# A change to a kernel

A Trainium2 kernel in raw Bass. Each change is traced through the code before it is run; then its result is given, and at the end why.

## The inputs

From the reference program:

~~~python
D_MODEL = 1024
BATCH = 1
SEQ = 512
DEPTH = 1
ROPE_THETA = 500000.0
EPS = 1e-6
Q_BLOCK = 128
NEG = -1e30
MLA_HEADS = 8
MLA_NOPE = 64
MLA_ROPE = 32
MLA_QK = MLA_NOPE + MLA_ROPE
MLA_V = 64
MLA_Q_LORA = 768
MLA_KV_LORA = 256
NSA_HEADS = 8
NSA_KV_GROUPS = 2
NSA_REP = NSA_HEADS // NSA_KV_GROUPS
NSA_HEAD = 64
NSA_ROT = NSA_HEAD // 4
CMP_LEN = 32
CMP_STRIDE = 16
CMP_HIDDEN = 256
SEL_LEN = 64
SEL_TOP = 8
SEL_Q_BLOCK = 64
WINDOW = 256
N_NSA_BRANCH = 3
FORCE_BONUS = 1e4
KV_W = NSA_KV_GROUPS * NSA_HEAD
N_BRANCH = 2
D_FF = -(-8 * D_MODEL // (3 * 256)) * 256
N_MOD = 6
IN_SIZES = (MLA_Q_LORA, MLA_KV_LORA, MLA_ROPE, NSA_HEADS * NSA_HEAD,
            KV_W, KV_W, KV_W, KV_W, KV_W, KV_W,
            NSA_HEADS * N_NSA_BRANCH, D_MODEL, D_MODEL)
D_IN = sum(IN_SIZES)
DEPTH_2 = 2
HEAD_DIM = 64
N_HEADS = D_MODEL // HEAD_DIM
N_HEADS_A = N_HEADS // 4
N_HEADS_B = N_HEADS // 4
N_HEADS_C = N_HEADS - N_HEADS_A - N_HEADS_B
WIDTH_A = N_HEADS_A * HEAD_DIM
def setup_inputs(seed=0):
    out = dict(first_inputs(seed))
    for name, value in second_inputs(seed + 1).items():
        if name != "x":
            out[name + "_2"] = value
    return out
def setup_inputs(seed=0):
    import zlib
    import numpy as np
    out = dict(_drawn_inputs(seed))
    spreads = {}
    factors = {'norm1_gain': 8.0,
     'mla_q_a_gain': 8.0,
     'mla_kv_a_gain': 8.0,
     'mla_q_gain': 8.0,
     'mla_k_gain': 8.0,
     'nsa_q_gain': 8.0,
     'nsa_kc_gain': 8.0,
     'nsa_ks_gain': 8.0,
     'nsa_kw_gain': 8.0,
     'cmp_pos_k': 8.0,
     'cmp_w1_k': 3.048,
     'cmp_w2_k': 3.172,
     'cmp_pos_v': 4.097,
     'norm2_gain': 7.092,
     'g_mix_2': 2.992,
     'lambda_k1_2': 4.108,
     'lambda_q2_2': 2.84,
     'g_diff_2': 42.848,
     'g_ffn_2': 7.945,
     'conv_b_2': 15.498,
     'g_final_2': 22.924}
    for name, (base, spread) in spreads.items():
        noise = np.random.default_rng([zlib.crc32(name.encode()), seed]).standard_normal(out[name].shape)
        drawn = base * np.exp(spread * noise) if base else spread * noise
        out[name] = __import__('jax').numpy.asarray(drawn.astype(out[name].dtype))
    for name, factor in factors.items():
        out[name] = (out[name] * factor).astype(out[name].dtype)
    return out
~~~

## The kernel

This version passes the check below. Parts that the changes do not touch are left out, as marked.

~~~python
import math
from contextlib import ExitStack
import numpy as np
import concourse.bass as bass
from concourse import mybir
D_MODEL, SEQ = 1024, 512
P = 128
KD = D_MODEL // P
TT = SEQ // P
LAYERS = 2
MLA_HEADS, MLA_NOPE, MLA_ROPE, MLA_V = 8, 64, 32, 64
MLA_QK = MLA_NOPE + MLA_ROPE
Q_LORA, KV_LORA = 768, 256
HEADS, GROUPS, HD = 8, 2, 64
REP = HEADS // GROUPS
# ... lines 16 to 38 left out
HALVED = N_UP - 4
OPERAND = {"M1": "A11", "M5": "S1", "M4": "A22", "M6": "S2", "M2": "A12", "M3": "S4", "M7": "S3"}
RING = 8
class Products:
    def __init__(self, n_slabs):
        self.order = []
        for n in range(n_slabs + 1):
            if n < n_slabs:
                self.order += [("M1", n), ("M5", n)]
            if n > 0:
                self.order.append(("M4", n - 1))
            if n < n_slabs - 1:
                self.order += [("M6", n), ("M2", n), ("M3", n), ("M7", n)]
            if n == n_slabs - 1:
                self.order += [("M6", n), ("M3", n), ("M7", n), ("M2", n)]
        self.at = {p: j for j, p in enumerate(self.order)}
        total = len(self.order)
        self.slot = [j % RING for j in range(total - 4)] + [4, 5, 6, 7]
        self.before, held = [], {}
# ... lines 58 to 60 left out
        self.after = {before: j for j, before in enumerate(self.before) if before is not None}
        self.free = [max(held[0], held[1]), max(held[2], held[3])]
        self.done, self.pool_low, self.dve_low = [], [], []
        done = pool = vec = 0
        for what, _ in self.order:
            done += what != "M4"
            vec += OPERAND[what] in ("S1", "S4")
            pool += OPERAND[what] in ("A11", "S2", "A12", "S3")
            self.done.append(done)
            self.pool_low.append(pool)
            self.dve_low.append(vec)
PRODUCTS = Products(HALVED)
# ... lines 73 to 95 left out
def build(nc, xT_d, slabs_d, ada_d, c_d, cols_d, rows_d, consts_d, strips_d, pos_d, cpos_d,
# ... lines 97 to 101 left out
    with ctx:
# ... lines 103 to 127 left out
        def at(name, offset, shape, dt=f32):
# ... lines 129 to 213 left out
        w_sums = [s_low[:, 0], s_low[:, 1]] + [aux[:, 1, 512 * i:512 * i + 512].rearrange("p (k f) -> p k f", k=4)
# ... lines 215 to 232 left out
        PS = ctx.enter_context(nc.psum_tensor("PS", [P, 8, 512], f32))
# ... lines 234 to 266 left out
        hi_done, slab_split, slab_used = sem("hi_done"), sem("slab_split"), sem("slab_used")
        zero_ready = sem("zero_ready")
        ada_loaded = [sem("ada_loaded0"), sem("ada_loaded1")]
        ada_used = sem("ada_used")
        arrived = {"pe": sem("pe_arrived"), "act": sem("act_arrived"), "dve": sem("dve_arrived")}
        x_ready, sq_ready, mean_ready, root_ready = sem("x_ready"), sem("sq_ready"), sem("mean_ready"), sem("root_ready")
        pair_ready = sem("pair_ready")
        part_ready, part_hi, part_low = sem("part_ready"), sem("part_hi"), sem("part_low")
        banks_drained, bank_done, bank_free = sem("banks_drained"), sem("bank_done"), sem("bank_free")
        act_low_ready, rotated, lam_summed = sem("act_low_ready"), sem("rotated"), sem("lam_summed")
        diff_sq, diff_sum, diff_root, diff_ready = sem("diff_sq"), sem("diff_sum"), sem("diff_root"), sem("diff_ready")
        up_drained, up_first = sem("up_drained"), sem("up_first")
        silu_ready, prod_ready, act_hi_ready = sem("silu_ready"), sem("prod_ready"), sem("act_hi_ready")
        gain_hi, gain_low = sem("gain_hi"), sem("gain_low")
        tok_sum, tok_root, tok_inv = sem("tok_sum"), sem("tok_root"), sem("tok_inv")
        conv_started, conv_ready = sem("conv_started"), sem("conv_ready")
        heads_sq, heads_sum, heads_root = sem("heads_sq"), sem("heads_sum"), sem("heads_root")
        latents_sq, latents_sum, latents_root = sem("latents_sq"), sem("latents_sum"), sem("latents_root")
        angles_ready, trig_ready = sem("angles_ready"), sem("trig_ready")
        stage_ready = sem("stage_ready")
        cmp_turned, cmp_act, cmp_dve, flat_ready = sem("cmp_turned"), sem("cmp_act"), sem("cmp_dve"), sem("flat_ready")
        cmp_hidden, hidden_ready = sem("cmp_hidden"), sem("hidden_ready")
        hidden_turned, hid_copied = sem("hidden_turned"), sem("hid_copied")
        cmp_out, cmp_taken, ck_root, ck_ready = sem("cmp_out"), sem("cmp_taken"), sem("ck_root"), sem("ck_ready")
        q_ready, ks_ready, kw_ready, sig_ready = sem("q_ready"), sem("ks_ready"), sem("kw_ready"), sem("sig_ready")
        nsa_turned, nsa_act, nsa_dve = sem("nsa_turned"), sem("nsa_act"), sem("nsa_dve")
        ck_turned, ckk_ready = sem("ck_turned"), sem("ckk_ready")
        c_scored, c_masked, c_shifted, c_probs = sem("c_scored"), sem("c_masked"), sem("c_shifted"), sem("c_probs")
        c_turned, c_copied_act, c_copied_dve = sem("c_turned"), sem("c_copied_act"), sem("c_copied_dve")
        c_valued, c_taken_act, c_taken_dve = sem("c_valued"), sem("c_taken_act"), sem("c_taken_dve")
        c_summed, latents_ready = sem("c_summed"), sem("latents_ready")
        latents_inv = sem("latents_inv")
        q_taken_act, q_taken_dve = sem("q_taken_act"), sem("q_taken_dve")
        kv_done, kv_taken = sem("kv_done"), sem("kv_taken")
        mla_sq, mla_sum, mla_root, mla_inv = sem("mla_sq"), sem("mla_sum"), sem("mla_root"), sem("mla_inv")
        mla_q_ready, mla_k_ready = sem("mla_q_ready"), sem("mla_k_ready")
        mla_turned, mla_act, mla_dve = sem("mla_turned"), sem("mla_act"), sem("mla_dve")
        attended, combined = sem("attended"), sem("combined")
        lam_ready = sem("lam_ready")
        early_hi, early_low, up_scaled = sem("early_hi"), sem("early_low"), sem("up_scaled")
        last_taken_act, last_taken_dve = sem("last_taken_act"), sem("last_taken_dve")
        turned = sem("turned")
        turned_act, turned_dve = sem("turned_act"), sem("turned_dve")
        scores_ready, scores_masked, probs_ready = sem("scores_ready"), sem("scores_masked"), sem("probs_ready")
        probsT_ready, copied_act, copied_dve = sem("probsT_ready"), sem("copied_act"), sem("copied_dve")
        pv_done, out_used = sem("pv_done"), sem("out_used")
        x_shifted = sem("x_shifted")
        plain_first, plain_silu, plain_done = sem("plain_first"), sem("plain_silu"), sem("plain_done")
        w_summed, op_hi, op_pool_low, op_dve_low = sem("w_summed"), sem("op_hi"), sem("op_pool_low"), sem("op_dve_low")
        op_used, snapped = sem("op_used"), sem("snapped")
        c11_taken, c12_taken, c21_taken, c22_taken = (sem("c11_taken"), sem("c12_taken"), sem("c21_taken"),
                                                      sem("c22_taken"))
        gates_silu, pair_done, b_hi_ready, b_low_ready = (sem("gates_silu"), sem("pair_done"), sem("b_hi_ready"),
                                                          sem("b_low_ready"))
        stored = sem("stored")
        UP0 = N_IN + N_TAIL + N_QB + N_KVB + N_GATE + N_OM + N_ON + N_WOUT
        HALVED0 = UP0 + N_UP - HALVED
        F_HALVED = N_UP - HALVED
# ... lines 325 to 335 stand in the diff
            return raw[:, (HALVED0 + n) % 2, :].rearrange("p (k f) -> p k f", k=KD)
        def halves_of(n):
            return g_all[:, n // 2 % 2] if n % 2 == 0 else a_all[:, F_HALVED + n - 1:F_HALVED + n + 1, :]
        block = ctx.enter_context(nc.Block())
        @block.sync
        def _(sp):
            def load_first_ada(k):
                for u in (0, 1):
                    sp.dma_start(first_row(k, u), ada_d[KD * u + k]).then_inc(ada_first_loaded[k], 16)
            def load_slab(slot, n):
                src = slabs_d[n] if isinstance(n, int) else slabs_d[ds(n, 1)].rearrange("o p f -> (o p) f")
                sp.dma_start(raw[:, slot, :], src).then_inc(slab_loaded[slot], 16)
            def load_ada(slot, n, home):
                sp.dma_start(home[:, slot, :], ada_d[n]).then_inc(ada_loaded[slot], 16)
            def row_column(name):
                a = ROWS[name][0]
                return rows_d[a:a + MLA_NOPE].rearrange("(p o) -> p o", o=1)
            sp.dma_start(crow[:], c_d.partition_broadcast(P)).then_inc(crow_loaded, 16)
            sp.dma_start(xT[:], xT_d).then_inc(x_loaded, 16)
            for dst, src in ((consts[:], consts_d), (cols[:], cols_d)):
                sp.dma_start(dst, src).then_inc(const_loaded, 16)
            for k in (0, 1, 2):
                load_first_ada(k)
            load_slab(0, 2)
            for k in (3, 4):
                load_first_ada(k)
            load_slab(1, 3)
            for k in (5, 6, 7):
                load_first_ada(k)
            for dst, src in ((rows[:], rows_d.partition_broadcast(P)), (strip2[:], strips_d[0]),
                             (posi[:, 0:2 * TT], pos_d), (posi[0:N_CMP, TT * 2:TT * 2 + 1], cpos_d),
                             (posi[N_CMP:N_PAIR, TT * 2:TT * 2 + 1], cpos_d),
                             (q_cols[0:MLA_NOPE, 0:1], row_column("mla_q")),
                             (q_cols[0:MLA_NOPE, 1:2], row_column("mla_k")),
                             (cmpp[:], cmpp_d), (cmpw2[:], cmpw2_d)):
                sp.dma_start(dst, src).then_inc(rest_loaded, 16)
            def two_slabs(i):
                for s in (0, 1):
                    sp.wait_ge(slab_split, 2 * i + (s - 1))
                    load_slab(s, 2 * i + s)
            def some_ada(o, part, home, first=None, ks=range(KD)):
                for k in ks:
                    if o + k >= 2:
                        sp.wait_ge(ada_used, o + k - 1)
                    if first and k < 2:
                        sp.wait_ge(*first)
                    load_ada(k % 2, KD * part + k, home)
            for s in (0, 1):
                sp.wait_ge(slab_split, s + 1)
                load_slab(s, s)
            gates0 = (N_IN + N_TAIL + N_QB + N_KVB) // 2
            with sp.Fori(2, gates0) as i:
                two_slabs(i)
            two_slabs(gates0)
            two_slabs(gates0 + 1)
            some_ada(0, 3, ada_late, first=(mla_q_ready, 1))
            some_ada(KD, 2, aux, first=(attended, 1), ks=range(4))
            gates2 = 2 * gates0 + 4
# ... lines 394 to 415 left out
        def _(pool):
# ... lines 417 to 422 left out
            def split(slot, n, nth, first=False, piece=SLAB, size=SLAB):
# ... lines 424 to 431 left out
                for c in cuts:
                    low = nc.gpsimd.tensor_tensor(w_lo[:, slot, c], raw[:, slot, c], w_hi[:, slot, c].bitcast(f32),
                                                  ALU.subtract)
                low.then_inc(slab_split, 1)
            def halved_low():
                for j, (what, n) in enumerate(PRODUCTS.order):
                    name = OPERAND[what]
                    if name in ("S1", "S4"):
                        continue
                    if name == "A22":
                        pool.wait_ge(w_summed, 4 * n + 4)
                    pool.wait_ge(op_hi, j + 1)
                    nc.gpsimd.tensor_tensor(ring_slot(w_lo, j), operand(j), ring_slot(w_hi, j).bitcast(f32), ALU.subtract
                                            ).then_inc(slab_split if name == "A22" else op_pool_low, 1)
                own.skipped += HALVED + 1
            def split_first(n):
                pool.wait_ge(slab_loaded[n], 16)
                cuts = [slice(a, a + PIECE) for a in range(0, SLAB, PIECE)]
                def low(j):
                    pool.wait_ge(piece_hi, 4 * n + j + 1)
                    nc.gpsimd.tensor_tensor(w_lo[:, n, cuts[j]], raw[:, n, cuts[j]], w_hi[:, n, cuts[j]].bitcast(f32),
                                            ALU.subtract).then_inc(piece_split, 1)
# ... lines 454 to 466 left out
            def rotate(x, tmp, n):
# ... lines 468 to 478 left out
                nc.gpsimd.tensor_tensor(x1, a, b, ALU.subtract)
# ... lines 480 to 528 left out
            for n in [mlp0] + [mlp0 + N_UP + N_DOWN + layer * PER_LAYER + first for layer in range(LAYERS)
# ... lines 530 to 534 left out
                if n == mlp0:
                    for k in (n + 2, n + 3):
                        pool.wait_ge(hi_done, k + 1)
                        nc.gpsimd.tensor_tensor(w_lo[:, k % 2, :], raw[:, k % 2, :], w_hi[:, k % 2, :].bitcast(f32),
                                                ALU.subtract).then_inc(slab_split, 1)
                    halved_low()
                    at = HALVED0 + HALVED
                    pool.wait_ge(op_hi, len(PRODUCTS.order) + 2)
                    for u in (0, 1):
                        cut = slice(512 * u, 512 * u + 512)
                        if u:
                            pool.wait_ge(op_dve_low, PRODUCTS.dve_low[-1] + 1)
                        low = nc.gpsimd.tensor_tensor(w_lo[:, 0, cut], raw[:, 0, cut], w_hi[:, 0, cut].bitcast(f32),
                                                      ALU.subtract)
# ... lines 549 to 726 left out
        def _(pe):
# ... lines 728 to 874 left out
                    for s in (1, 2):
                        one((par + s) % 2, 2 * i + (base + s), 4 * i + 2 * s, False, False)
                for s in (N_DOWN - 2, N_DOWN - 1):
                    if s == N_DOWN - 1:
                        pe.wait_ge(act_low_ready, at_.ffn)
                    one((par + s) % 2, base + s, 2 * s, False, s == N_DOWN - 1)
                at_.slab += N_DOWN
            def project_halves(t):
                base, par = at_.slab, at_.slab % 2
                def bank_ready(b):
                    if b > 3:
                        pe.wait_ge(c11_taken, HALVED)
                    elif b > 1:
                        pe.wait_ge(c12_taken, HALVED if b == 2 + (HALVED - 1) % 2 else HALVED - 1)
                    else:
                        pe.wait_ge(c21_taken, HALVED if b == (HALVED - 1) % 2 else HALVED - 1)
                for s in range(N_DOWN):
                    pe.wait_ge(slab_split, base + s + 1)
                    if s == 0:
                        pe.wait_ge(b_low_ready, 2)
                    slab_features((par + s) % 2, 2, 1024, lambda k: b_hi[:, 2 * s + k, :], lambda k: b_lo[:, 2 * s + k, :],
                                  lambda b: b, s == 0, s == N_DOWN - 1,
                                  ready=(lambda k: pe.wait_ge(b_low_ready, 2 * s + k + 1)) if s else None,
                                  bank_ready=bank_ready if s == 0 else None,
                                  order=(4, 6, 7, 0, 2, 3, 5, 1) if s == 0 else range(KD) if s == N_DOWN - 1 else None,
                                  banks_signal=s == N_DOWN - 1)
                at_.slab += N_DOWN
            def up_halves():
                ready = part_waits()
                for half in (0, 1):
                    for u in (0, 1):
                        n = at_.slab + 2 * half + u
                        feature_slab_fill(n % 2, 2 * half + u, n, f_hi, f_lo, ready if half == u == 0 else None,
                                          plain_first)
                f4 = {"11": (0, 0), "12": (0, 256), "21": (4, 0), "22": (4, 256)}
                def moving(what, k):
                    if what in ("M1", "M2", "M3"):
                        k0, q0 = f4[{"M1": "11", "M2": "21", "M3": "22"}[what]]
                        return (f_hi[:, k0 + k, q0:q0 + 256], f_lo[:, k0 + k, q0:q0 + 256])
                    i = {"M5": 0, "M6": 1, "M7": 2, "M4": 3}[what]
                    return xs_hi[i][:, k, :], xs_lo[i][:, k, :]
                for j, (what, n) in enumerate(PRODUCTS.order):
                    if what == "M4":
                        pe.wait_ge(slab_split, HALVED0 + n + 1)
                        pe.wait_ge(c22_taken, n + 1)
                    elif what in ("M5", "M3"):
                        pe.wait_ge(op_dve_low, PRODUCTS.dve_low[j])
                    else:
                        pe.wait_ge(op_pool_low, PRODUCTS.pool_low[j])
                    if n == 0 and what in ("M5", "M6", "M7", "M4"):
                        pe.wait_ge(part_low, at_.part + {"M5": 1, "M6": 3, "M7": 2, "M4": 4}[what])
                    if what == "M1":
                        if n < 2:
                            pe.wait_ge(plain_done, n + 1)
                        if n >= 2:
                            pe.wait_ge(c21_taken, n - 1)
                    if what == "M5":
                        if n < 2:
                            pe.wait_ge(plain_done, n + 1)
# ... lines 934 to 946 stand in the diff
                        first = what in ("M1", "M5", "M2") and k == 0
                        nc.tensor.matmul(out, wh[:, k, :], xh, start=first, stop=False, skip_group_check=True)
                        nc.tensor.matmul(out, wh[:, k, :], xl, start=False, stop=False, skip_group_check=True)
                        last = nc.tensor.matmul(out, wl[:, k, :], xh, start=False, stop=k == 3, skip_group_check=True)
                    last.then_inc(slab_used if what == "M4" else op_used, 1)
                at_.part += 4
                at_.slab += N_UP
            def feature_slab_fill(slot, quarter, n, hi, lo, ready=None, first_signal=None, bank_ready=None):
                pe.wait_ge(slab_split, n + 1)
                slab_features(slot, 8, 256, lambda k: hi[:, k, :], lambda k: lo[:, k, :],
                              lambda b: 2 * quarter + b, True, True, ready=ready, bank_ready=bank_ready,
                              order=(0, 1) if first_signal and not ready else None, first_signal=first_signal)
            def gates():
                ready, par = part_waits(), at_.slab % 2
                for q in range(4):
                    if q >= 2:
                        pe.wait_ge(turned_dve, at_.turn_d - (2 if q == 2 else 0))
                    feature_slab_fill((par + q) % 2, q, at_.slab + q, g_hi, g_lo, ready if q == 0 else None)
                for q in range(4):
                    pe.wait_ge(banks_drained, at_.drain + q + 1)
                    feature_slab_fill((par + q) % 2, q, at_.slab + 4 + q, g_hi, g_lo)
                at_.slab += N_GATE
                at_.drain += N_GATE
            def early_pair(base, layer):
                def bank_free_of(b):
                    if b == 0:
                        pe.wait_ge(pair_ready, at_.pairs + 1)
                    else:
                        pe.wait_ge(x_ready, at_.x + 2)
                feature_slab_fill(base % 2, 0, base, u_hi, u_lo,
                                  lambda k: pe.wait_ge(early_low, KD * layer + k + 1), up_first, bank_free_of)
                squares_mean(t3, 4)
                at_.x += KD
                feature_slab_fill((base + 1) % 2, 1, base + 1, u_hi, u_lo, None, up_first)
            def ffn_up(early=None):
                base, par, drained = at_.slab, at_.slab % 2, at_.ffn
                ready = part_waits()
                def pair(i, half, guarded):
                    for u in (0, 1):
                        if guarded:
                            pe.wait_ge(act_low_ready, 4 * i + (drained + 2 * half - 2))
                        feature_slab_fill((par + u) % 2, 2 * half + u, 4 * i + (base + 2 * half + u), f_hi, f_lo,
                                          ready if not guarded and half == u == 0 else None, up_first)
                if early is None:
                    pair(0, 0, False)
                    pair(0, 1, False)
                else:
                    early_pair(base, early)
                    for u in (0, 1):
                        feature_slab_fill((par + u) % 2, 2 + u, base + 2 + u, f_hi, f_lo, ready if u == 0 else None,
                                          up_first)
                with pe.Fori(1, FB // 4) as i:
                    pair(i, 0, True)
                    pair(i, 1, True)
                pair(FB // 4, 0, True)
                at_.slab += N_UP
                at_.ffn += FB
            def turn(items, split=False, bank0=0, ready=None):
                counts = None if split else turned_counts(items)
# ... lines 1006 to 1370 left out
        def _(act):
# ... lines 1372 to 1622 left out
            at_.slab = N_IN + N_TAIL
            at_.slab += N_QB + N_KVB
            high_parts(t2, g_hi, mod[:, 0:KD])
            turn_split_high(om_splits, bank0=4)
            for q in range(N_GATE):
                act.wait_ge(slab_used, at_.slab + q + 1)
                A(gate[:, 2 * q:2 * q + 2, :], PS[:, 2 * (q % 4):2 * (q % 4) + 2, :],
                  ACT.Sigmoid).then_inc(banks_drained, 1)
            turn_split_high(on_splits)
            for k in range(KD):
                act.wait_ge(part_ready, at_.part + k + 1)
                A(m_hi[:, k, :], PS[:, k, :] if k < 2 else mrg[:, k, :], ACT.Copy).then_inc(part_hi, 1)
            at_.part += KD
            at_.slab += N_GATE + N_OM + N_ON + N_WOUT
            def early_parts(t, gain):
                A(small[:, 8:9], eps_c, ACT.Sqrt)
                for k in range(KD):
                    act.wait_ge(x_ready, at_.x + k + 1)
                    A(PS[:, k, :] if k in (0, 2, 4) else t[:, k, :], xT[:, k, :], ACT.Square).then_inc(sq_ready, 1)
                    A(u_hi[:, k, :], xT[:, k, :], ACT.Copy, scale=gain[:, k:k + 1]).then_inc(early_hi, 1)
                at_.x += KD
                at_.norms += 1
                act.wait_ge(mean_ready, at_.norms)
                at_.roots += 1
                A(t[:, KD, :], PS[:, 4, :], ACT.Sqrt, bias=eps_c).then_inc(root_ready, 1)
                high_parts(t, f_hi)
            def mlp_halves():
                shift = mod[:, 3 * KD:4 * KD]
                norm(t3, f_hi, shift)
                for k in range(KD):
                    act.wait_ge(part_low, at_.part - KD + k + 1)
                    A(t3[:, k, :], t3[:, k, :], ACT.Identity, bias=shift[:, k:k + 1]).then_inc(x_shifted, 1)
                def whole_high(n):
                    act.wait_ge(slab_loaded[n % 2], 16 * (n // 2) + 16)
                    act.wait_ge(slab_split, n)
                    act.wait_ge(slab_used, n - 1)
                    A(w_hi[:, n % 2, :], raw[:, n % 2, :], ACT.Copy).then_inc(hi_done, 1)
                whole_high(HALVED0 - 2)
                for n, i in enumerate((0, 2, 1, 3)):
                    act.wait_ge(part_ready, at_.part + n + 1)
                    A(xs_hi[i][:], x_sums[i][:], ACT.Copy).then_inc(part_hi, 1)
                at_.part += 4
                def plain(f):
                    half, b = divmod(f, 2)
                    if b == 0:
                        act.wait_ge(plain_first, 2 * half + 1)
                    else:
                        act.wait_ge(slab_used, at_.slab + 2 * half + 1)
                    if f > 0:
                        act.wait_ge(plain_done, f)
                    A(g_one[:], PS[:, 4 * half + b, :], ACT.Silu).then_inc(plain_silu, 1)
                def high(j):
                    what, n = PRODUCTS.order[j]
                    name = OPERAND[what]
                    before = PRODUCTS.before[j]
                    if before is None:
                        act.wait_ge(slab_used, HALVED0 - 1 + j // 4)
                    elif PRODUCTS.order[before][0] == "M4":
                        act.wait_ge(slab_used, HALVED0 + PRODUCTS.order[before][1] + 1)
                    else:
                        act.wait_ge(op_used, PRODUCTS.done[before])
                    if name[0] == "S":
                        act.wait_ge(w_summed, 4 * n + {"S1": 1, "S3": 2, "S2": 3, "S4": 4}[name])
                    else:
                        act.wait_ge(slab_loaded[(HALVED0 + n) % 2], 16 * ((HALVED0 + n) // 2) + 16)
                    A(ring_slot(w_hi, j), operand(j), ACT.Copy).then_inc(op_hi, 1)
                def b_high(f):
                    if f < F_HALVED:
                        act.wait_ge(plain_done, f + 1)
                    else:
                        act.wait_ge(pair_done, HALVED // 2 if f > 15 else (f - F_HALVED) // 2 + 1)
                    A(b_hi[:, f, :], a_all[:, f, :], ACT.Copy).then_inc(b_hi_ready, 1)
                plain(0)
                whole_high(HALVED0 - 1)
                plain(1)
                for j in range(4):
                    high(j)
                plain(2)
                plain(3)
                for j in range(4, RING - 1):
                    high(j)
                for p, (what, n) in enumerate(PRODUCTS.order):
                    to = halves_of(n)
                    if what == "M4":
                        act.wait_ge(slab_used, HALVED0 + n + 1)
                        A(to[:, 1, 0:256], PS[:, n % 2, 0:256], ACT.Copy).then_inc(c21_taken, 1)
                        if n % 2 == 0:
                            act.drain()
                            act.wait_ge(c12_taken, n + 1)
                            act.wait_ge(c22_taken, n + 1)
                            A(to, to, ACT.Silu).then_inc(gates_silu, 1)
                    if what == "M1":
                        if n % 2 == 0 and n >= 4:
                            act.wait_ge(pair_done, n // 2 - 1)
                        act.wait_ge(op_used, PRODUCTS.done[p])
                        A(to[:, 0, 0:256], PS[:, n % 2, 0:256], ACT.Copy).then_inc(snapped, 1)
                    if what == "M5":
                        act.wait_ge(op_used, PRODUCTS.done[p])
                        A(to[:, 1, 256:512], PS[:, 2 + n % 2, 0:256], ACT.Copy).then_inc(snapped, 1)
                    if what == "M6":
                        act.wait_ge(op_used, PRODUCTS.done[p])
                        A(to[:, 0, 256:512], PS[:, n % 2, 0:256], ACT.Copy).then_inc(snapped, 1)
                    if p == 0:
                        high(RING - 1)
                    if p in PRODUCTS.after:
                        high(PRODUCTS.after[p])
                    if what == "M5" and n == HALVED - 1:
                        b_high(0)
                        b_high(1)
                    if p == PRODUCTS.free[0]:
                        act.wait_ge(slab_loaded[0], 16 * ((HALVED0 + HALVED) // 2) + 16)
                        act.wait_ge(slab_used, HALVED0 + HALVED - 1)
                        for u in (1, 0):
                            act.wait_ge(op_used, PRODUCTS.done[PRODUCTS.free[u]])
                            A(w_hi[:, 0, 1024 * u:1024 * u + 1024], raw[:, 0, 1024 * u:1024 * u + 1024], ACT.Copy
                              ).then_inc(op_hi, 1)
                for f in range(2, FB):
                    b_high(f)
                at_.slab += N_UP + N_DOWN
            def mlp(layer):
                early_parts(t3, col("ffn", layer * KD, KD))
                fill0, f0 = at_.slab, at_.ffn
                def filled(i, half, b, slabs):
                    if b == 0:
                        act.wait_ge(up_first, 4 * i + (f0 + 2 * half + slabs))
# ... lines 1748 to 1827 left out
        def _(dve):
# ... lines 1829 to 1831 left out
            def then(_ins):
                dve.drain()
            def low_part(k, t, hi, lo, shift=None):
                dve.wait_ge(part_hi, at_.part + k + 1)
                if shift is None:
                    V.tensor_tensor(lo[:, k, :], t[:, k, :], hi[:, k, :].bitcast(f32), ALU.subtract
                                    ).then_inc(part_low, 1)
                else:
                    V.scalar_tensor_tensor(out=lo[:, k, :], in0=t[:, k, :], scalar=shift[:, k:k + 1],
                                           in1=hi[:, k, :].bitcast(f32), op0=ALU.add, op1=ALU.subtract
# ... lines 1842 to 1866 left out
            def residual(n, t, factor=None, gained=None, early=None, layer=None):
                at_.slab += n
                low0 = KD * at_.mixes
                def gained_low(k):
                    dve.wait_ge(gain_hi, low0 + k + 1)
                    V.scalar_tensor_tensor(out=f_lo[:, k, :], in0=xT[:, k, :], scalar=gained[:, k:k + 1],
                                           in1=f_hi[:, k, :].bitcast(f32), op0=ALU.mult, op1=ALU.subtract
                                           ).then_inc(gain_low, 1)
                def early_part(k):
                    dve.wait_ge(early_hi, KD * layer + k + 1)
                    V.scalar_tensor_tensor(out=u_lo[:, k, :], in0=xT[:, k, :], scalar=early[:, k:k + 1],
                                           in1=u_hi[:, k, :].bitcast(f32), op0=ALU.mult, op1=ALU.subtract
# ... lines 1879 to 1918 left out
            def turn_split_low(items, bank0=0):
                for n, (_, hi, lo, gain) in enumerate(items):
                    dve.wait_ge(turned_act, at_.turn_a + n + 1)
                    V.scalar_tensor_tensor(out=lo, in0=PS[:, (bank0 + n) % 8, :], scalar=1.0 if gain is None else gain,
                                           in1=hi.bitcast(f32), op0=ALU.mult, op1=ALU.subtract
# ... lines 1924 to 1929 left out
            def reduce_angles(ang, k, cosv, sinv):
                magic = 1.5 * 2.0 ** 23
                then(V.tensor_scalar(k, ang, 1.0 / (2 * math.pi), magic, ALU.mult, ALU.add))
                then(V.tensor_scalar(k, k, magic, None, ALU.subtract))
# ... lines 1934 to 1939 left out
            def rotate(x1, x2, cosv, sinv, tmp, n):
# ... lines 1941 to 1948 left out
                V.tensor_tensor(x1, a, b, ALU.subtract)
# ... lines 1950 to 2053 left out
            def first_low(k):
                dve.wait_ge(part_hi, k + 1)
                V.scalar_tensor_tensor(out=h_lo[:, k, :], in0=PS[:, 5, :], scalar=sh1[:, k:k + 1],
                                       in1=h_hi[:, k, :].bitcast(f32), op0=ALU.add, op1=ALU.subtract
# ... lines 2058 to 2175 left out
            V.tensor_tensor(mv, mv, mn3.unsqueeze(3).to_broadcast([P, REP * TT, GROUPS, N_CMP]), ALU.subtract
# ... lines 2177 to 2182 left out
            s4 = sums.rearrange("p (r t g) -> p r t g", r=REP, t=TT)
            then(V.tensor_tensor(s4, s4, const("rowvalid").unsqueeze(1).unsqueeze(3)
# ... lines 2185 to 2246 left out
            attend(nsa_jobs + mla_jobs, (ring_n,), s_banks=3, also=mla_also)
            meet()
            dve.wait_ge(inv_kept, 1)
            scaled(t2, g_hi, g_lo, inv_rms[:], sc1, sh1)
            turn_split_low(om_splits, bank0=4)
            modulate_more(KD, 2, aux, crow[:])
            modulate_more(2 * KD, 4, aux, crow[:])
            turn_split_low(on_splits)
            V.tensor_copy(aux[:, 0, :], crow[:])
            then(V.tensor_tensor(mod[:, 2 * KD:5 * KD], mod[:, 2 * KD:5 * KD], col("ada_b", 2 * KD, 3 * KD), ALU.add))
            then(V.scalar_tensor_tensor(out=sc2, in0=sc2, scalar=1.0, in1=col("norm2", 0, KD), op0=ALU.add,
                                        op1=ALU.mult))
            at_.slab = N_IN + N_TAIL + N_QB + N_KVB + N_GATE + N_OM
            def gate_mla(k):
                V.tensor_tensor(mrg[:, k, :], PS[:, k, :], gate[:, k, :], ALU.mult).then_inc(bank_free, 1)
            def merged_low(k, total):
                dve.wait_ge(part_hi, at_.part + k + 1)
                V.tensor_tensor(m_lo[:, k, :], total, m_hi[:, k, :].bitcast(f32), ALU.subtract).then_inc(part_low, 1)
            def gate_nsa(k):
                o = PS[:, k, :]
                V.tensor_tensor(o, o, gate[:, KD + k, :], ALU.mult)
                dve.drain()
                V.tensor_tensor(o if k < 2 else mrg[:, k, :], o, mrg[:, k, :], ALU.add).then_inc(part_ready, 1)
                if k == 1:
                    for j in (0, 1):
                        merged_low(j, PS[:, j, :])
                        dve.drain().then_inc(bank_free, 1)
                if k > 1:
                    dve.drain().then_inc(bank_free, 1)
            dve.wait_ge(banks_drained, N_IN // 2 + 1 + N_GATE)
            banks(gate_mla)
            at_.slab += N_ON
            banks(gate_nsa)
            for k in range(2, KD):
                merged_low(k, mrg[:, k, :])
            at_.part += KD
            residual(N_WOUT, t3, gt1)
            def mlp_halves():
                norm(t3, f_hi, f_lo, sc2, sh2)
                dve.wait_ge(x_shifted, KD)
                b11, b12, b21, b22 = (t3[:, k:k + 4, q:q + 256] for k in (0, 4) for q in (0, 256))
                x1, x2, x3, x4 = x_sums
                V.tensor_tensor(x1[:], b12, b11, ALU.subtract).then_inc(part_ready, 1)
                then(V.tensor_tensor(x3[:], b22, b12, ALU.subtract).then_inc(part_ready, 1))
                then(V.tensor_tensor(x2[:], b22, x1[:], ALU.subtract).then_inc(part_ready, 1))
                V.tensor_tensor(x4[:], b21, x2[:], ALU.subtract).then_inc(part_ready, 1)
                for n, i in enumerate((0, 2, 1, 3)):
                    dve.wait_ge(part_hi, at_.part + n + 1)
                    V.tensor_tensor(xs_lo[i][:], x_sums[i][:], xs_hi[i][:].bitcast(f32), ALU.subtract
                                    ).then_inc(part_low, 1)
                at_.part += 4
                def plain(f):
                    half, b = divmod(f, 2)
                    if b == 0:
                        dve.wait_ge(plain_first, 2 * half + 2)
                    else:
                        dve.wait_ge(slab_used, at_.slab + 2 * half + 2)
                    dve.wait_ge(plain_silu, f + 1)
                    V.tensor_tensor(a_all[:, f, :], g_one[:], PS[:, 4 * half + 2 + b, :], ALU.mult).then_inc(plain_done, 1)
# ... lines 2306 to 2312 stand in the diff
                    if n > 0:
                        dve.wait_ge(op_pool_low, PRODUCTS.pool_low[PRODUCTS.at["M7", n - 1]])
                    then(V.tensor_tensor(s3, a11, a21, ALU.subtract).then_inc(w_summed, 1))
                    then(V.tensor_tensor(s2, s1, a11, ALU.subtract).then_inc(w_summed, 1))
                    V.tensor_tensor(s4, a12, s2, ALU.subtract).then_inc(w_summed, 1)
                def low(what, n):
                    j = PRODUCTS.at[what, n]
                    dve.wait_ge(op_hi, j + 1)
                    V.tensor_tensor(ring_slot(w_lo, j), operand(j), ring_slot(w_hi, j).bitcast(f32), ALU.subtract
                                    ).then_inc(op_dve_low, 1)
                def used(what, n):
                    dve.wait_ge(op_used, PRODUCTS.done[PRODUCTS.at[what, n]])
                def take_22(n):
                    used("M7", n)
                    to = halves_of(n)[:, 1, 256:512]
                    V.tensor_tensor(to, PS[:, n % 2, 0:256], to, ALU.add).then_inc(c22_taken, 1)
# ... lines 2329 to 2335 stand in the diff
                    to = halves_of(n)[:, 0, 256:512]
                    V.tensor_tensor(to, PS[:, 2 + n % 2, 0:256], to, ALU.add).then_inc(c12_taken, 1)
                def multiply(i):
                    dve.wait_ge(gates_silu, i + 1)
                    dve.wait_ge(c21_taken, 2 * i + 2)
                    dve.drain()
                    to = halves_of(2 * i + 1)
                    V.tensor_tensor(to, halves_of(2 * i), to, ALU.mult).then_inc(pair_done, 1)
                def b_low(f):
                    dve.wait_ge(b_hi_ready, f + 1)
                    V.tensor_tensor(b_lo[:, f, :], a_all[:, f, :], b_hi[:, f, :].bitcast(f32), ALU.subtract
                                    ).then_inc(b_low_ready, 1)
                plain(0)
                plain(1)
                sums(0)
                low("M5", 0)
                plain(2)
                plain(3)
                low("M3", 0)
                for n in range(HALVED):
                    if n > 0:
                        take_22(n - 1)
                    if n + 1 < HALVED:
                        sums(n + 1)
                        low("M5", n + 1)
                    if n > 0 and n % 2 == 0:
                        multiply(n // 2 - 1)
                    if n + 1 < HALVED:
                        take_11(n)
                        low("M3", n + 1)
                        take_12(n)
                b_low(0)
                b_low(1)
                take_12(HALVED - 1)
                take_22(HALVED - 1)
                dve.wait_ge(op_hi, len(PRODUCTS.order) + 1)
                V.tensor_tensor(w_lo[:, 0, 1024:2048], raw[:, 0, 1024:2048], w_hi[:, 0, 1024:2048].bitcast(f32),
                                ALU.subtract).then_inc(op_dve_low, 1)
                take_11(HALVED - 1)
                for f in range(2, 8):
                    b_low(f)
                multiply(HALVED // 2 - 1)
                for f in range(8, FB):
                    b_low(f)
                at_.slab += N_UP
                modulate_more(3 * KD, 5, ada_last, aux[:, 0, :])
                then(V.tensor_tensor(gt2, gt2, col("ada_b", 5 * KD, KD), ALU.add))
                residual(N_DOWN, t4, gt2, col("mix", 0, KD))
            def mlp(layer):
                norm(t3, f_hi, f_lo, col("ffn", layer * KD, KD))
                f0 = at_.ffn
                def one(i, half, b):
                    f = 4 * i + (2 * half + b)
                    n = 4 * i + (f0 + 2 * half + b + 1)
                    g = PS[:, 4 * half + b, :]
                    dve.drain()
                    dve.wait_ge(conv_started, 4 * i + (at_.conv + 2 * half + b + 1))
                    for tap in (1, 0):
                        for t, bank, fb in ((tg, 4 * half + b, 0), (tv, 4 * half + 2 + b, FB)):
# ... lines 2395 to 2406 left out
                    V.tensor_tensor(a_lo[:, ds(f, 1), :], g.unsqueeze(1), a_hi[:, ds(f, 1), :].bitcast(f32), ALU.subtract
# ... lines 2408 to 2432 left out
            for layer in range(LAYERS):
# ... lines 2434 to 2465 left out
                then(V.tensor_tensor(lam_c, small[:, 5:6], small[:, 4:5], ALU.subtract))
                then(V.tensor_scalar(lam_c, lam_c, LAM_INIT[layer], None, ALU.subtract))
# ... lines 2468 to 2473 left out
                def o2_low(n, i):
                    dve.wait_ge(turned_act, at_.turn_a + n + 1)
                    V.tensor_tensor(o2_splits[i][2], PS[:, 3, :], o2_splits[i][1].bitcast(f32), ALU.subtract
# ... lines 2477 to 2588 left out
~~~

## The check

Each version is built for the chip and then run in the instruction-level simulator with its race detector on. The run must end, and the outputs must be finite and agree with the reference within bounds. A version can fail by a data race, a semaphore race, a deadlock, NaN or inf, wrong values, a read of memory that it has not written, or a refusal by the build. The simulator fills memory that was never written with NaN and refuses most reads of bytes that still belong to an earlier tile.

## Change 1, to the kernel above

~~~diff
--- before.py
+++ after.py
@@ -325,11 +325,15 @@
         def ring_slot(t, j):
             slot = PRODUCTS.slot[j]
             return t[:, slot // 4, 512 * (slot % 4):512 * (slot % 4) + 512].rearrange("p (k f) -> p k f", k=4)
+        def sum_of(i, n):
+            if i in (2, 3) or n == 0:
+                return w_sums[i - 1]
+            return PS[:, 6 if i == 1 else 7, :].rearrange("p (k f) -> p k f", k=4)
         def operand(j):
             what, n = PRODUCTS.order[j]
             name = OPERAND[what]
             if name[0] == "S":
-                return w_sums[int(name[1]) - 1]
+                return sum_of(int(name[1]), n)
             r, c = int(name[1]) - 1, int(name[2]) - 1
             return slab_blocks(n)[:, 4 * c:4 * c + 4, 128 * r:128 * r + 128]
         def slab_blocks(n):
@@ -934,13 +938,13 @@
                         if n >= 2:
                             pe.wait_ge(c12_taken, n - 1)
                     if what == "M2":
-                        if n < 4:
-                            pe.wait_ge(plain_done, 3 + n % 2)
-                        if n >= 4:
-                            pe.wait_ge(c11_taken, n - 3)
+                        if n < 2:
+                            pe.wait_ge(plain_done, 3 + n)
+                        if n >= 2:
+                            pe.wait_ge(c11_taken, n - 1)
                     if what in ("M6", "M3", "M7"):
                         pe.wait_ge(snapped, 3 * n + {"M6": 1, "M3": 2, "M7": 3}[what])
-                    out = PS[:, 4 + n % 4 if what == "M2" else 2 + n % 2 if what in ("M5", "M3") else n % 2, 0:256]
+                    out = PS[:, 4 + n % 2 if what == "M2" else 2 + n % 2 if what in ("M5", "M3") else n % 2, 0:256]
                     wh, wl = ring_slot(w_hi, j), ring_slot(w_lo, j)
                     for k in range(4):
                         xh, xl = moving(what, k)
@@ -2306,7 +2310,7 @@
                 def sums(n):
                     w = slab_blocks(n)
                     a11, a12, a21, a22 = (w[:, k:k + 4, f:f + 128] for f in (0, 128) for k in (0, 4))
-                    s1, s2, s3, s4 = w_sums
+                    s1, s2, s3, s4 = (sum_of(i, n) for i in (1, 2, 3, 4))
                     dve.wait_ge(slab_loaded[(HALVED0 + n) % 2], 16 * ((HALVED0 + n) // 2) + 16)
                     dve.drain()
                     V.tensor_tensor(s1, a21, a22, ALU.add).then_inc(w_summed, 1)
@@ -2329,7 +2333,7 @@
                 def take_11(n):
                     used("M2", n)
                     to = halves_of(n)[:, 0, 0:256]
-                    V.tensor_tensor(to, PS[:, 4 + n % 4, 0:256], to, ALU.add).then_inc(c11_taken, 1)
+                    V.tensor_tensor(to, PS[:, 4 + n % 2, 0:256], to, ALU.add).then_inc(c11_taken, 1)
                 def take_12(n):
                     used("M3", n)
                     dve.wait_ge(snapped, 3 * n + 3)
~~~

### Trace

1. Hunks in order.
- Hunk 1: new `sum_of(i, n)`. S2, S3 and all sums at n = 0 stay in `w_sums` (SBUF). For n > 0, S1 moves to `PS[:, 6, :]` and S4 to `PS[:, 7, :]`, viewed as [128, 4, 128] fp32. `operand(j)` returns it, so ScalarE `high(j)` and VectorE `low` now read PSUM.
- Hunk 2: M2's output bank goes from `4 + n % 4` to `4 + n % 2`. Its waits become `plain_done >= 3 + n` for n < 2 and `c11_taken >= n - 1` otherwise.
- Hunk 3: VectorE `sums(n)` writes s1 and s4 through `sum_of`.
- Hunk 4: `take_11` reads bank `4 + n % 2`.

2. Legality and shape. A bank holds 512 fp32, and 4 × 128 = 512. All writes are fp32.
- `s1 = a21 + a22`: SBUF inputs, PSUM output.
- `s2 = s1 - a11`: one PSUM input.
- `s4 = a12 - s2`: SBUF inputs, PSUM output.
- `low`: `operand(j)` from PSUM, `ring_slot(w_hi, j)` from SBUF, so one PSUM input.
- GpSimd's `halved_low` has `if name in ("S1", "S4"): continue`, so it never gets a PSUM operand.

`PS` is already [P, 8, 512], so no space is added and no refusal follows.

3. First use of banks 6 and 7. The plain fills use `2 * quarter + b`, so banks 0 to 7. `plain(2)` reads bank 6 and `plain(3)` reads bank 7 on VectorE.
- `plain(2)` waits `plain_first >= 4`. `plain(3)` waits `slab_used >= at_.slab + 4`, the end of the last fill.
- `sums(0)` precedes them and uses SBUF.
- `sums(1)` follows `plain(3)` and runs `dve.drain()` before writing s1, so the write to bank 6 comes after both reads and after TensorE's fills.
- ScalarE's `plain(f)` reads banks 0, 1, 4 and 5 only.

Closed by the `n == 0` case and the drain.

4. M2 bank reuse.
- M2(0) writes bank 4 and waits `plain_done >= 3`. That increment follows `plain_silu >= 3`, ScalarE's read of bank 4.
- M2(1) writes bank 5 and waits `plain_done >= 4`.
- M2(2) writes bank 4 and waits `c11_taken >= 1`, which is `take_11(0)`.
- In general M2(n) waits for `take_11(n-2)`, the previous reader of that bank.

Can the tighter wait deadlock? `take_11(n-2)` runs in VectorE trip n-2, after `low("M5", n-1)`. That needs `high` of M5(n-1), whose ring predecessor lies 8 products earlier. `used("M2", n-2)` is also earlier than M2(n) on TensorE. No cycle forms. `first` stays true for M2 at k = 0, so each group starts clean.

5. Product order. j0 M1(0), j1 M5(0), j2 M6(0), j3 M2(0), j4 M3(0), j5 M7(0), j6 M1(1), j7 M5(1), j8 M4(0), j9 M6(1), j10 M2(1), j11 M3(1), j12 M7(1), j13 M1(2), j14 M5(2), j15 M4(1). Operands are M5 = S1, M6 = S2, M3 = S4, M7 = S3. `w_summed` counts s1, s3, s2, s4 as 4n+1 to 4n+4.

6. Overwrite of bank 6 across trips. `sums(n+1)` writes s1. The readers of S1(n) are ScalarE `high(M5, n)`, VectorE `low("M5", n)` and the s2 op. `low("M5", n)` waits `op_hi >= j + 1`, which completes ScalarE's read, and it precedes `sums(n+1)`, whose drain closes the VectorE reads.

Bank 7 follows the same pattern: `low("M3", n)` runs in trip n-1, waits for `high(M3, n)`, and precedes the drains in `sums(n+1)`. Both write-after-read hazards are ordered.

7. Two engines in bank 6 within one trip. For n = 1, ScalarE `high(7)` waits `op_used` or `slab_used` for its ring slot and `w_summed >= 4·1 + 1 = 5`, which is s1's increment. It then reads `PS[:, 6, :]`.

VectorE, after s1, waits `op_pool_low`, runs s3 (`w_summed` 6), drains, and runs `V.tensor_tensor(s2, s1, a11, ALU.subtract)`, which reads `PS[:, 6, :]` on all 128 partitions.

Does anything order these two reads?
- ScalarE waits for 5, not for 7, which is s2's increment.
- VectorE's waits before s2 are `slab_loaded` and `op_pool_low >= pool_low[M7, 0]`. The latter implies GpSimd saw `op_hi >= 6`, that is `high(5)`.
- `high(7)` raises `op_hi` to 8, which VectorE first waits for in `low("M5", 1)`, after s2.
- On ScalarE, `high(RING - 1)` is issued at p = 0, after waits on M1(0) and `slab_used`, and none of these depends on `w_summed >= 7`.

So the two reads are unordered. For n = 2, `high(14)` waits `w_summed >= 9`, while VectorE's wait reaches only `high(12)`. The gap recurs on every trip up to `HALVED - 1`.

8. Is read against read a fault? In SBUF the same pair was harmless. The Trainium skill, "PSUM — Partial Sum Buffer", states that two engines on one bank × quadrant at once raise `PSUM_COLLISION`, a ScalarE read with a VectorE read included, and that colliding readers mostly get wrong data. Its rule is to guard by bank × quadrant. Both engines are released by the completion of s1, so overlap is realistic as well as formally unordered. This is a PSUM bank conflict on bank 6.

9. Bank 7 within a trip. s4 is written at `w_summed` 4n+4, `high(M3, n)` waits for exactly that, and `low("M3", n)` waits `op_hi`. The chain is write, ScalarE read, VectorE read, with nothing else touching the bank.

10. Hand-over to `project_halves`. For s = 0 the order is (4, 6, 7, 0, 2, 3, 5, 1), and `bank_ready` for b > 3 waits `c11_taken >= HALVED`. That increment comes from `take_11(HALVED - 1)`. `low("M5", HALVED - 1)` and `low("M3", HALVED - 1)` run in trip `HALVED - 2`, many VectorE instructions earlier, each after ScalarE's read. Banks 4 and 5 are covered by the same count. No further fault is seen; the body of `slab_features` is left out.

11. Values. Only storage locations change, and `take_11` and M2 agree on `4 + n % 2`. VectorE writes leave the written-bits alone, and `project_halves` passes `s == 0` as the start flag for banks 6 and 7. The arithmetic is unchanged.

12. Weighing. No refusal, deadlock or unwritten read follows from the printed lines. The one fault is the unordered ScalarE read in `high(7)` and VectorE read in the s2 op on bank 6, first met in `sums(1)`. It counts only as a bank conflict, since neither access writes, and the Trainium skill does not say whether the race detector flags a read against a read, which leaves room for a pass. The forecast is a data race by PSUM bank conflict.

Verdict before the run: it fails with a data race (chance of passing: 30 in 100).

### Result

The version failed with a data race.

~~~text
PsumBankConflict: PSUM bank conflict (core 0): DVE READ(PS) and the earlier Activation READ(PS) both use PSUM bank 6, partitions 0-31, and nothing orders them: the earlier instruction is Activation instruction #379 and engine DVE is only synchronized with Activation instructions through #376.
Prior Instruction I-12543 : ACT Activation wait:S[w_summed]>=5 out=[dt.float32r@w_hi_set+3584:[[4096, 128], [1, 512]]] in=[dt.float32@PS_set+3072:[[4096, 128], [1, 512]], 0, 1, 0] func=ActivationFunctionType.Copy  update:S[op_hi]++1
Current Instruction I-15952 : DVE TensorTensor out=[dt.float32@s_low_128_set+512:[[1024, 128], [1, 512]]] in=[dt.float32@PS_set+3072:[[4096, 128], [1, 512]], dt.float32@raw_set+2048:[[4096, 128], [256, 4], [1, 128]]] op=AluOpType.subtract  update:S[w_summed]++1
~~~

## Trying a fix

Step 7 found it: the Activation read waiting `S[w_summed]>=5` is `high(7)`, and the DVE TensorTensor is s2 of `sums(1)`, whose increment is 7. Both read bank 6. The S1 conversion must wait for s2, count 4n+3.

~~~diff
--- before.py
+++ after.py
@@ -1687,5 +1687,5 @@
                         act.wait_ge(op_used, PRODUCTS.done[before])
                     if name[0] == "S":
-                        act.wait_ge(w_summed, 4 * n + {"S1": 1, "S3": 2, "S2": 3, "S4": 4}[name])
+                        act.wait_ge(w_summed, 4 * n + {"S1": 3, "S3": 2, "S2": 3, "S4": 4}[name])
                     else:
                         act.wait_ge(slab_loaded[(HALVED0 + n) % 2], 16 * ((HALVED0 + n) // 2) + 16)
~~~

ScalarE now reads bank 6 only after s2 has completed, and VectorE's next read there already waits for `op_hi`. The new risk is a deadlock: s2(n) needs GpSimd's low part of M7(n-1), but the `high` of that product precedes `high` of M5(n) on ScalarE, so no cycle appears. Bank 7 has one reader at a time. The left-out ring lines and `slab_features` leave a small doubt. Chance of passing: 88 in 100.

The patched version passed the check.

The run confirms that waiting for the s2 increment orders the bank 6 reads and brings no deadlock in the simulator; the patched version was not run on a chip. It cures the fault and keeps both sums in PSUM. It gives up the overlap of ScalarE's S1 copy with the s3 and s2 ops. At n = 0, where S1 lies in `w_sums`, that extra order is not needed.

## Why change 1 failed

The deciding rule is in the Trainium skill, "PSUM — Partial Sum Buffer": two engines on one bank × quadrant collide, read against read included. Before the change the same two reads were just as unordered, but S1 lay in `w_sums` in SBUF, so no PSUM bank was shared. A chip would be harmed whenever the reads overlap: colliding readers mostly get wrong data (not run on a chip).

The trace in hindsight. Step 7 decided it, and step 8 supplied the rule. One sentence of step 8 is loose: the completion of s1 releases ScalarE, but VectorE must still pass its `op_pool_low` wait and run s3 before the s2 op reads bank 6. The verdict is not affected.

The result settles step 12's doubt: the race detector does flag a ScalarE read against a VectorE read of one PSUM bank. The recurrence on later trips, such as `high(14)`, follows from the code, but the failing run stopped at the first pair. The patched version's wait covers every trip by the same count.

Several places rested on left-out lines, among them these three. The ring predecessor in steps 4 and 7 needs the lines that fill `PRODUCTS.before`. Step 10's hand-over and step 11's reading of `s == 0` as the start flag need `slab_features`. The trace named no second fault, and the run of the patched version showed none.

To carry over. When an intermediate moves from SBUF into a PSUM bank, list every TensorE, ScalarE and VectorE access to that bank, reads included, and check that each pair on two different engines that shares a 32-partition quadrant is ordered. A wait on the producer alone leaves the two readers unordered against each other.
